# A change to a kernel

A Trainium2 kernel in raw Bass. Each change is traced through the code before it is run; then its result is given, and at the end why.

## The inputs

From the reference program:

~~~python
D_MODEL = 1024
BATCH = 1
SEQ = 256
DEPTH = 2
N_EVEN = (DEPTH + 1) // 2
N_ODD = DEPTH // 2
BLOCK = 128
EPS = 1e-6
MLA_HEADS = 8
MLA_NOPE = 64
MLA_ROPE = 32
MLA_V = 64
MLA_Q_RANK = 256
MLA_KV_RANK = 128
ROPE_THETA = 10000.0
DIL_HEADS = 8
DIL_HD = 64
DIL_PATTERNS = ((128, 1), (512, 4), (2048, 16))
DIFF_HEADS = 4
DIFF_HD = 64
SB_HEADS = 8
SB_HD = 64
REL_BUCKETS = 32
REL_MAX_DIST = 2048
REL_MAPS = 8
D_FF = 2816
N_EXPERTS = 8
TOP_K = 2
D_FF_EXPERT = 3584
MLA_IN = MLA_Q_RANK + MLA_KV_RANK + MLA_ROPE
EVEN_IN = MLA_IN + 3 * DIL_HEADS * DIL_HD
EVEN_MIX = MLA_HEADS * MLA_V + DIL_HEADS * DIL_HD
DIFF_W = DIFF_HEADS * 2 * DIFF_HD
ODD_IN = 3 * DIFF_W + 3 * SB_HEADS * SB_HD
ODD_MIX = DIFF_W + SB_HEADS * SB_HD
kernel_name = 'hybrid_mla_dilated_diff_stickbreak_moe'
F32 = jnp.float32
~~~

The reference program's inputs, by name, type and shape:

~~~text
x: float32 [1, 256, 1024]
c: float32 [1, 1024]
rel_bias: float32 [32, 8]
ada_mix_w: float32 [2, 1024, 3072]
ada_mix_b: float32 [2, 3072]
mix_pre_g: float32 [2, 1024]
mix_post_g: float32 [2, 1024]
ada_ffn_w: float32 [2, 1024, 3072]
ada_ffn_b: float32 [2, 3072]
ffn_pre_g: float32 [2, 1024]
ffn_post_g: float32 [2, 1024]
e_w_in: float32 [1, 1024, 1952]
e_q_norm_g: float32 [1, 256]
e_w_uq: float32 [1, 256, 768]
e_kv_norm_g: float32 [1, 128]
e_w_ukv: float32 [1, 128, 1024]
e_w_out: float32 [1, 1024, 1024]
ffn_w_gate: float32 [1, 1024, 2816]
ffn_w_up: float32 [1, 1024, 2816]
ffn_w_down: float32 [1, 2816, 1024]
o_w_in: float32 [1, 1024, 3072]
diff_lq1: float32 [1, 64]
diff_lk1: float32 [1, 64]
diff_lq2: float32 [1, 64]
diff_lk2: float32 [1, 64]
diff_sub_g: float32 [1, 128]
o_w_out: float32 [1, 1024, 1024]
router_w: float32 [1, 1024, 8]
router_b: float32 [1, 8]
moe_w_gate: float32 [1, 8, 1024, 3584]
moe_w_up: float32 [1, 8, 1024, 3584]
moe_w_down: float32 [1, 8, 3584, 1024]
~~~

## The kernel

This version passes the check below. Parts that the changes do not touch are left out, as marked.

~~~python
import math
from contextlib import ExitStack
import numpy as np
import concourse.bass as bass
from concourse import mybir
F32 = mybir.dt.float32
F32R = mybir.dt.float32r
I32 = mybir.dt.int32
U32 = mybir.dt.uint32
ACT = mybir.ActivationFunctionType
ALU = mybir.AluOpType
AX = mybir.AxisListType
P = 128
D = 1024
S = 256
KT = D // P
# ... lines 17 to 23 left out
D_FF, D_FFE, NE = 2816, 3584, 8
FB = 256
RING = 6
UNIT = 2048
UCOL = UNIT // KT
# ... lines 29 to 34 left out
EVEN_UP0 = GATE0 + 4
EVEN_OUT0 = EVEN_UP0 + 4
DENSE0 = EVEN_OUT0 + 4
DENSE_NB = D_FF // FB
ODD_IN0 = DENSE0 + 3 * DENSE_NB
ODD_OUT0 = ODD_IN0 + 12
MOE0 = ODD_OUT0 + 4
MOE_NB = D_FFE // FB
PIECES = 3 * KT
ACT_PIECES = 15
CREDIT = 8
# ... lines 46 to 80 left out
def build(nc, A, out):
    ctx = ExitStack()
    def sb(name, shape, dt=F32, scope=None):
        return (scope or ctx).enter_context(nc.sbuf_tensor(name, shape, dt))
    def sem(name):
        return ctx.enter_context(nc.semaphore(name))
    ring = [sb(f"ring{i}", [P, UNIT]) for i in range(RING)]
    k_ident, k_ones = sb("k_ident", [P, P]), sb("k_ones", [P, P])
# ... lines 89 to 92 left out
    x_sb = sb("x_sb", [P, 2, D])
    y_sb = sb("y_sb", [P, 2, D])
    xn = sb("xn", [P, 2, D])
    hT = sb("hT", [P, KT, S])
    gate_row = sb("gate_row", [P, D])
    post_row = sb("post_row", [P, D])
    ada_bg = sb("ada_bg", [P, 3 * D])
    ada_w2 = [sb(f"ada_w{i}", [P, D]) for i in range(2)]
    c_col, c_silu = sb("c_col", [P, KT]), sb("c_silu", [P, KT])
# ... lines 102 to 107 stand in the diff
    lam_s, lam_e, lam, sub_scaled = sb("lam_s", [P, 2]), sb("lam_e", [P, 2]), sb("lam", [P, 1]), sb("sub_scaled", [P, 1])
    at = ExitStack()
    ada_fg = sb("ada_fg", [P, 3 * D], scope=at)
    qT, kT = sb("qT", [P, 8, S], scope=at), sb("kT", [P, 8, S], scope=at)
    qT2, kT2 = sb("qT2", [P, 4, S], scope=at), sb("kT2", [P, 4, S], scope=at)
# ... lines 113 to 115 left out
    lat_sq, lat_v = (y_sb[:, c, :].rearrange("p (i t) -> p i t", i=4) for c in range(2))
    lat_t, lat_r = (xn[:, c, :].rearrange("p (i t) -> p i t", i=4) for c in range(2))
# ... lines 118 to 128 left out
    w_hi = [sb(f"w_hi{i}", [P, UNIT], F32R, ff) for i in range(3)]
    w_lo = [sb(f"w_lo{i}", [P, UNIT], F32R, ff) for i in range(3)]
# ... lines 131 to 136 left out
    y_tok = hT_flat.rearrange("p (c d) -> p c d", c=2)
# ... lines 138 to 144 left out
    ps = ctx.enter_context(nc.psum_tensor("ps", [P, 8, 512], F32))
    MOD_BANK, GATE_BANK, XT_BANK = (0, 5, 1, 5), (6, 6, 2, 6), (4, 0, 4, 0)
    bias_dram = nc.dram_tensor("bias_dram", (2, 8, P, TRI), F32, kind="Internal").ap()
    landed = [sem(f"landed{i}") for i in range(RING)]
    consts_in, x_in, rows_in = sem("consts_in"), sem("x_in"), sem("rows_in")
    c_ready = sem("c_ready")
    ada_unit_used, even_unit_used, odd_unit_used = sem("ada_unit_used"), sem("even_unit_used"), sem("odd_unit_used")
    ada_fg_ready, ada_bg_step, ada_bg_ready = sem("ada_fg_ready"), sem("ada_bg_step"), sem("ada_bg_ready")
    ada_bg_in = [sem(f"ada_bg_in{i}") for i in range(2)]
    mod_ps, mod_used, mod_ready, gate_ps, gate_sb = (sem(n) for n in ("mod_ps", "mod_used", "mod_ready", "gate_ps", "gate_sb"))
    c_in, early_in, ada_multiplied = sem("c_in"), sem("early_in"), sem("ada_multiplied")
    rs_var, rs_sqrt, ssq_ready, rs_done = sem("rs_var"), sem("rs_sqrt"), sem("ssq_ready"), sem("rs_done")
    xn_dve, xn_act, xT_ps, hT_dve, hT_act = sem("xn_dve"), sem("xn_act"), sem("xT_ps"), sem("hT_dve"), sem("hT_act")
    dve_chain, act_chain = sem("dve_chain"), sem("act_chain")
    bias_ps, bias_sb, bias_out, bias_in = sem("bias_ps"), sem("bias_sb"), sem("bias_out"), sem("bias_in")
    knope_ps, proj_dve, proj_act = sem("knope_ps"), sem("proj_dve"), sem("proj_act")
    lat_act, lat_ps, lat_ready, rot_ps, rope_ready = sem("lat_act"), sem("lat_ps"), sem("lat_ready"), sem("rot_ps"), sem("rope_ready")
    s_ps, s_free, s_max, p_exp, p_ready, pT_ps, pT_sb, o_ps, o_sb = (
        sem(n) for n in ("s_ps", "s_free", "s_max", "p_exp", "p_ready", "pT_ps", "pT_sb", "o_ps", "o_sb"))
# ... lines 164 to 170 stand in the diff
    class FfnSems:
        def __init__(self, name):
            self.x_hi, self.x_lo = ([sem(f"{name}_{n}{c}") for c in range(2)] for n in ("x_hi", "x_lo"))
            self.w_hi, self.w_lo, self.half_used = (sem(f"{name}_{n}") for n in ("w_hi", "w_lo", "half_used"))
            self.gu, self.silu, self.prod, self.hT_ps, self.h_hi, self.h_lo, self.down = (
                [sem(f"{name}_{n}{c}") for c in range(2)]
                for n in ("gu", "silu", "prod", "hT_ps", "h_hi", "h_lo", "down"))
    dense_s, moe_s = FfnSems("dense"), FfnSems("moe")
    pick_ready, pick_g_ready, pick_gT_ps, pick_gT_sb = sem("pick_ready"), sem("pick_g_ready"), sem("pick_gT_ps"), sem("pick_gT_sb")
    gath_ps, ytok_dve, ytok_act = ([sem(f"{n}{c}") for c in range(2)] for n in ("gath_ps", "ytok_dve", "ytok_act"))
    x_tok_dve, x_tok_act, x_tok_dve1, x_tok_act1 = (sem(n) for n in ("x_tok_dve", "x_tok_act", "x_tok_dve1", "x_tok_act1"))
    x_tok_mul = [sem(f"x_tok_mul{c}") for c in range(2)]
    scat_ps, y_added = sem("scat_ps"), sem("y_added")
    class Chain:
        def __init__(self, eng, s):
            self.eng, self.s, self.n = eng, s, 0
        def mark(self, ins):
            self.n += 1
            return ins.then_inc(self.s, 1)
        def wait(self):
            self.eng.wait_ge(self.s, self.n)
        def link(self, ins):
            self.mark(ins)
            self.wait()
    class Unit:
        def __init__(self, n):
            self.n, self.slot = n, ring[n % RING]
        def wait(self, eng, more_uses=0):
            eng.wait_ge(landed[self.n % RING], 32 * (self.n // RING + 1) + 32 * more_uses)
# ... lines 200 to 208 left out
    def bias_tiles(eng, v):
        src = bias_dram[v, 0, 0, :]
# ... lines 211 to 214 left out
    def rsqrt_act(v, r):
        rs_count["act"] += 1
        nc.scalar.wait_ge(rs_var, rs_count["act"])
        nc.scalar.activation(r, v, ACT.Sqrt).then_inc(rs_sqrt, 1)
    def rsqrt_dve(dve, chain, sums, v, t, r):
# ... lines 220 to 229 left out
        nc.vector.tensor_tensor(r, r, t, ALU.mult).then_inc(rs_done, 1)
# ... lines 231 to 233 left out
    for name, dst in (("neg_suffix", k_neg_suffix), ("neg_ones", k_neg_ones),
                      ("before", k_before), ("causal", k_causal), ("strict", k_strict), ("strict01", k_strict01),
                      ("iota", k_iota), ("cos", k_cos), ("sin", k_sin), ("rot", k_rot), ("vec_cols", vec_g), ("router_cols", rw_sb)):
# ... lines 237 to 253 left out
    def _(sp):
        sp.dma_start(c_col[:], A["c_cols"]).then_inc(c_in, 16)
        def slot_free(n):
# ... lines 257 to 259 left out
            for lo, hi, s, before in ((0, EVEN_IN0, ada_unit_used, 0), (EVEN_IN0, GATE0, even_unit_used, 0),
                                      (GATE0, EVEN_UP0, ada_unit_used, ADA_UNITS), (EVEN_UP0, DENSE0, even_unit_used, 6),
                                      (ODD_IN0, MOE0, odd_unit_used, 0)):
                if lo <= old < hi:
                    sp.wait_ge(s, before + old - lo + 1)
            if DENSE0 <= old < ODD_IN0:
                sp.wait_ge(dense_s.w_lo, CREDIT + old - DENSE0 + 1)
        def load(n, src, k):
            slot_free(n)
            w = src.shape[-1]
            dst = ring[n % RING][:, 0:k * w].rearrange("p (k n) -> p k n", k=k)
            for a in (0, k // 2):
                b = a + k // 2
                sp.dma_start(dst[:, a:b, :], src[:, a:b, :]).then_inc(landed[n % RING], 16)
        def ada(n, u):
            g, kp = u // 4, u % 4
            src = A["ada_w"][0].rearrange("(k p) n -> p k n", p=P)[:, 2 * kp:2 * kp + 2, g * D:(g + 1) * D]
            load(n, src, 2)
        for u in range(ADA_UNITS):
            ada(u, u)
            if u == 2:
                sp.dma_start(x_sb[:], A["x"][0].rearrange("(c p) d -> p c d", p=P)).then_inc(x_in, 16)
# ... lines 282 to 284 left out
        for i in range(4):
            load(EVEN_IN0 + 2 + i, cols(w_in, MLA_IN + i * UCOL), KT)
        for i in range(4):
            ada(GATE0 + i, ADA_UNITS + i)
        load(EVEN_UP0, A["e_w_uq"][0].rearrange("(k p) n -> p k n", p=P), 2)
        load(EVEN_UP0 + 1, A["e_w_ukv"][0].rearrange("p (k n) -> p k n", k=2), 2)
        for i in range(2):
            load(EVEN_UP0 + 2 + i, cols(w_in, MLA_IN + (4 + i) * UCOL), KT)
        sp.wait_ge(bias_sb, 1)
        for i in range(2):
            copies = bias_v[:, i, :].unsqueeze(1).to_broadcast([8, P, TRI])
            sp.dma_start(bias_dram[i], copies).then_inc(bias_out, 16)
        sp.wait_ge(bias_out, 32)
# ... lines 298 to 304 stand in the diff
            down = w_down.rearrange("o (g k p) d -> (o p) g k d", p=P, k=2)
            def free(idx, it):
                sp.wait_ge(lo_done, more + it * 6 + (CREDIT + idx + 1 - RING))
            def gate_up(idx, b, half, it=0):
                r = ring[(u0 + idx) % RING][:].rearrange("p (k n) -> p k n", k=4)
                s = landed[(u0 + idx) % RING]
                c0 = b * FB
                k0 = 4 * half
                src_g, src_u = gate[:, k0:k0 + 4, bass.ds(c0, FB)], up[:, k0:k0 + 4, bass.ds(c0, FB)]
                free(idx, it)
                sp.dma_start(r[:, :, 0:FB], src_g).then_inc(s, 16)
                sp.dma_start(r[:, :, FB:2 * FB], src_u).then_inc(s, 16)
            def down_rows(idx, b, it=0):
                r = ring[(u0 + idx) % RING][:].rearrange("p (k n) -> p k n", k=2)
                s = landed[(u0 + idx) % RING]
                src = down[:, bass.ds(b, 1), :, :].rearrange("p o k d -> p (o k) d")
                free(idx, it)
                for k in range(2):
                    sp.dma_start(r[:, k:k + 1, :], src[:, k:k + 1, :]).then_inc(s, 16)
            def step(s, idx, it=0):
# ... lines 325 to 332 stand in the diff
                step(2 * it + 1, 5, it)
                step(2 * it + 2, 8, it)
# ... lines 335 to 353 stand in the diff
        ada_w_k = A["ada_w"].rearrange("m (k p) n -> m p k n", p=P)
        def sub_layer(m, i, by_act):
            for n in range(PIECES + 1):
                if n < PIECES:
                    g, k = n // KT, n % KT
                    src = ada_w_k[m, :, k:k + 1, g * D:(g + 1) * D].rearrange("m p k n -> (m p) (k n)")
                    if n >= 2:
                        pool.wait_ge(ada_bg_step, 2 * PIECES * i + 2 * (n - 1))
                    nc.gpsimd.dma_start(ada_w2[n % 2][:], src).then_inc(ada_bg_in[n % 2], 16)
                if n >= 1:
# ... lines 364 to 367 left out
                    ck = c_silu[:, k:k + 1].to_broadcast([P, D])
                    done = 2 * PIECES * i + 2 * p
                    if p < by_act:
# ... lines 371 to 373 left out
                        else:
                            nc.gpsimd.tensor_tensor(acc, acc, w, ALU.add).then_inc(ada_bg_step, 2)
                    else:
                        pool.wait_ge(ada_bg_in[p % 2], 8 * PIECES * i + 16 * (p // 2 + 1))
                        if k == 0:
                            nc.gpsimd.tensor_tensor(acc, w, ck, ALU.mult).then_inc(ada_bg_step, 2)
                        else:
                            nc.gpsimd.tensor_tensor(w, w, ck, ALU.mult).then_inc(ada_bg_step, 1)
                            pool.wait_ge(ada_bg_step, done + 1)
                            nc.gpsimd.tensor_tensor(acc, acc, w, ALU.add).then_inc(ada_bg_step, 1)
# ... lines 384 to 391 left out
    def _(pe):
# ... lines 393 to 409 left out
        def gate(m):
            acc = ada_fg if m == 0 else ada_bg
            if m == 0:
                pe.wait_ge(ada_fg_ready, 3)
            for n in range(2):
                last = mm(ps[:, GATE_BANK[m] + n, :], k_ones[:], acc[:, 2 * D + n * 512:2 * D + (n + 1) * 512], start=True, stop=True)
            last.then_inc(gate_ps, 1)
            if m > 0:
                pe.wait_ge(gate_ps, m + 1)
                pe.sem_inc(mod_used, 1)
# ... lines 420 to 433 left out
        def unit(n, k):
            u = Unit(n)
            u.wait(pe)
# ... lines 437 to 460 left out
        for h in range(2):
            w = Unit(EVEN_IN0 + h)
            w.wait(pe)
# ... lines 464 to 469 left out
            last.then_inc(even_unit_used, 1)
        for i in range(4):
            if i == 2:
# ... lines 473 to 475 left out
                mm(ps[:, 2, S:2 * S], k_ones[:], lat_sq[:, 2, :], start=True, stop=True).then_inc(lat_ps, 1)
            features(EVEN_IN0 + 2 + i, 4 + i).then_inc(even_unit_used, 1)
        wq = Unit(EVEN_UP0)
        wq.wait(pe)
# ... lines 480 to 487 left out
        last.then_inc(even_unit_used, 1)
        wkv = Unit(EVEN_UP0 + 1)
        wkv.wait(pe)
# ... lines 491 to 501 left out
        last.then_inc(even_unit_used, 1)
        tokens(EVEN_UP0 + 2, 3, hT).then_inc(even_unit_used, 1)
        pe.wait_ge(proj_dve, 5)
        tokens(EVEN_UP0 + 3, 1, hT).then_inc(even_unit_used, 1)
# ... lines 506 to 521 left out
        def values(i, bank, rows, v, signal=True):
# ... lines 523 to 547 left out
        def out_projection(u0, used):
            for n in range(4):
                tokens(u0 + n, n, oT).then_inc(used, 1)
# ... lines 551 to 557 left out
        def ffn(f, u0, nb, flag=None, e=None, between=None, y_free=None):
            blk0 = 0 if e is None else e * nb
            un0 = 0 if e is None else e * (3 * nb)
            def w_ready(un):
                pe.wait_ge(f.w_hi, un + (CREDIT + 1))
                pe.wait_ge(f.w_lo, un + (CREDIT + 1))
# ... lines 564 to 590 left out
            def down(un, blk, first=False, final=False):
# ... lines 592 to 607 left out
                with_second(pe, flag, lambda: chunk(1).then_inc(f.down[1], 1), [f.down[1]])
                chunk(0).then_inc(f.down[0], 1)
# ... lines 610 to 625 left out
        pe.wait_ge(dense_s.x_hi[0], CREDIT + 1)
        pe.wait_ge(dense_s.x_lo[0], CREDIT + 1)
        ffn(dense_s, DENSE0, DENSE_NB, y_free=lambda: pe.wait_ge(gate_sb, 2))()
# ... lines 629 to 631 left out
        for i in range(12):
# ... lines 633 to 638 left out
            (tokens(ODD_IN0 + i, bank, hT) if i in (4, 5, 10, 11) else features(ODD_IN0 + i, bank)).then_inc(odd_unit_used, 1)
# ... lines 640 to 703 left out
        mm(ps[:, 1, 2 * NE:3 * NE], k_ones[:], r_mask[:, 1, :], start=False, stop=True).then_inc(pos_ps, 1)
# ... lines 705 to 746 left out
        with pe.Fori(0, NE) as e:
            last_flag, flag, next_flag = (flag_at(bass.ds(e + i, 1)) for i in range(3))
            pe.wait_ge(moe_s.h_lo[0], e * MOE_NB + CREDIT)
# ... lines 750 to 752 left out
            last_down = ffn(moe_s, MOE0, MOE_NB, flag, e, between=lambda: scatter(last_flag, e),
# ... lines 754 to 758 left out
        pe.wait_ge(moe_s.h_lo[0], NE * MOE_NB + CREDIT)
        pick_gates_T(NE)
        scatter(flag_at(slice(NE, NE + 1)), NE)
    @block.scalar
    def _(act):
        chain = Chain(act, act_chain)
        do = nc.scalar.activation
        for f in (dense_s, moe_s):
            for s in (f.w_hi, *f.silu, *f.h_hi, *f.x_hi):
                act.sem_inc(s, CREDIT)
        for s in ytok_act:
            act.sem_inc(s, CREDIT)
        for dst, src in EARLY_LOADS:
            act.dma_start(dst, src).then_inc(early_in, 16)
# ... lines 773 to 785 stand in the diff
            act.wait_ge(xT_ps, m + 1)
            act.wait_ge(mod_ready, m + 1)
            for j in (2, 3, 6, 7):
                last = do(hT[:, j, :], ps[:, XT_BANK[m] + j // 2, (j % 2) * S:(j % 2 + 1) * S], ACT.Identity,
                          scale=mod_scale[:, m, j:j + 1], bias=mod_shift[:, m, j:j + 1])
            last.then_inc(hT_act, 1)
        def multiply_pieces(a, b):
            for n in range(a, b):
# ... lines 794 to 796 left out
                do(ada_bg[:, g * D:(g + 1) * D] if k == 0 else w, w, ACT.Copy, scale=c_silu[:, k:k + 1]).then_inc(ada_multiplied, 1)
        act.wait_ge(c_in, 16)
        do(c_silu[:], c_col[:], ACT.Silu).then_inc(c_ready, 1)
        for dst, src in CONST_LOADS:
            act.dma_start(dst, src).then_inc(consts_in, 16)
        act.wait_ge(x_in, 16)
        prenorm(0)
        act.wait_ge(bias_ps, 1)
        do(bias_v, ps[0:8, 1:3, 0:TRI], ACT.Copy).then_inc(bias_sb, 1)
# ... lines 806 to 808 left out
        act.wait_ge(even_unit_used, 2)
# ... lines 810 to 814 left out
        act.wait_ge(even_unit_used, 4)
        do(qT2[:, 2:4, :], ps[:, 5, :], ACT.Copy).then_inc(proj_act, 1)
        rsqrt_act(lat_v[:, 0:2, :], lat_r[:, 0:2, :])
        multiply_pieces(7, 10)
        act.wait_ge(even_unit_used, 6)
        do(kT2[:, 2:4, :], ps[:, 7, :], ACT.Copy).then_inc(proj_act, 1)
        multiply_pieces(10, 12)
        act.wait_ge(even_unit_used, 7)
        do(qT[0:QK, 4:8, :], ps[0:QK, 6:8, :], ACT.Copy).then_inc(proj_act, 1)
        act.wait_ge(knope_ps, 1)
        do(kT[0:NOPE, 4:8, :], ps[0:NOPE, 2:4, :], ACT.Copy).then_inc(proj_act, 1)
        act.wait_ge(even_unit_used, 8)
        do(v1[:, 1, :], ps[:, 2, :], ACT.Copy).then_inc(proj_act, 1)
        multiply_pieces(12, ACT_PIECES)
        act.wait_ge(even_unit_used, 10)
        do(v2[:, :, S:2 * S], ps[:, 1, :], ACT.Copy).then_inc(proj_act, 1)
        SEG = ((0, S), (S, TRI))
        def exps(i, maps):
# ... lines 833 to 835 left out
            for m in range(maps):
                for g, (a, b) in enumerate(SEG):
                    last = do(pr[:, i % 2, m, a:b], sc[:, i % 2, m, a:b], ACT.Exp, bias=nmax[:, i % 2, m, g:g + 1],
                              accum_out=den[:, i % 2, m, g:g + 1])
            last.then_inc(p_exp, 1)
        def pT_copy(i, bank):
            act.wait_ge(pT_ps, i + 1)
            do(pt[:, i % 2, :], ps[:, bank + i % 2, 0:TRI], ACT.Copy).then_inc(pT_sb, 1)
        H0 = DIL_H + MLA_H
        for i in range(H0 + 3):
            if i < H0:
                exps(i, 1)
            if 2 <= i < H0 + 2:
                pT_copy(i - 2, 2)
            if i >= 3:
                h = i - 3
                act.wait_ge(o_ps, h + 1)
# ... lines 853 to 875 stand in the diff
            def hi(t, idx, blk, it=0):
                Unit(u0 + idx).wait(act, uses + it)
                act.wait_ge((f.half_used, f.gu[0], f.down[0])[t], blk + CREDIT)
                do(w_hi[t][:], ring[(u0 + idx) % RING][:], ACT.Copy).then_inc(f.w_hi, 1)
            def silu(blk):
                def chunk(c):
                    act.wait_ge(f.gu[c], blk + (CREDIT + 1))
                    act.wait_ge(f.prod[c], blk + CREDIT)
                    do(g_silu[:, c, :], ps[:, c, 0:FB], ACT.Silu).then_inc(f.silu[c], 1)
                with_second(act, flag, lambda: chunk(1), [f.silu[1]])
                chunk(0)
            def hidden(blk):
                def chunk(c):
                    act.wait_ge(f.hT_ps[c], blk + (CREDIT + 1))
                    act.wait_ge(f.down[c], blk + CREDIT)
                    do(h_hi[:, c, :], ps[:, 2 + c, 0:FB], ACT.Copy).then_inc(f.h_hi[c], 1)
                with_second(act, flag, lambda: chunk(1), [f.h_hi[1]])
                chunk(0)
            def step(s, idx, it=0):
                hi(0, idx, blk0 + s + 1, it)
                silu(blk0 + s)
# ... lines 897 to 904 stand in the diff
            turns = (nb - 2) // 2
            with act.Fori(0, turns) as it:
                step(2 * it + 1, 5, it)
                step(2 * it + 2, 8, it)
            for s in range(1 + 2 * turns, nb - 1):
                step(s, 2 + 3 * s)
# ... lines 911 to 923 stand in the diff
            act.wait_ge(odd_unit_used, i + 1)
            bank = ps[:, i % 8, :]
            if i in (5, 11):
                do((v1 if i == 5 else v2)[:, :, S:2 * S], bank, ACT.Copy).then_inc(proj_act, 1)
            else:
                dst = {1: qT, 3: kT, 7: qT2, 9: kT2}[i]
                do(dst[:, 2:4, :], bank, ACT.Copy, scale=HD ** -0.5 if i == 7 else 1.0).then_inc(proj_act, 1)
        act.wait_ge(lam_sum, 1)
        do(lam_e[:], lam_s[:], ACT.Exp).then_inc(lam_exp, 1)
        for j in range(DIFF_H + 3):
# ... lines 934 to 938 left out
            if j >= 3:
                h = j - 3
                act.wait_ge(o_ps, H0 + h + 1)
                do(latT[:, h, :], ps[:, 6 + h % 2, 0:S], ACT.Copy).then_inc(o_sb, 1)
                act.wait_ge(o_sb, H0 + h + 1)
                do(lat_sq[:, h, :], latT[:, h, :], ACT.Square).then_inc(dn_sq, 1)
        rsqrt_act(lat_v[:, 0:4, :], lat_r[:, 0:4, :])
        for i in range(SB_H + 2):
            if i < SB_H:
# ... lines 948 to 951 left out
                chain.link(do(t, ps[:, i % 2, 0:TRI], ACT.Abs))
                chain.link(do(t, t, ACT.Exp, scale=-1.0))
                do(t, t, ACT.Ln, bias=1.0).then_inc(z_ln, 1)
            if 1 <= i <= SB_H:
                h = i - 1
                act.wait_ge(a_sb, h + 1)
                if h >= 2:
                    act.wait_ge(so_ps, h - 1)
                do(pr[:, h % 2, 0, :], pr[:, h % 2, 1, :], ACT.Exp).then_inc(w_sb, 1)
            if i >= 2:
                h = i - 2
# ... lines 963 to 969 stand in the diff
        def gathered(s, n):
            own, other = ((x_tok_act, x_tok_dve), (x_tok_act1, x_tok_dve1))[s]
            act.wait_ge(gath_ps[s], n + (CREDIT + 1))
            act.wait_ge(moe_s.x_lo[0], n + (CREDIT + s))
            act.wait_ge(moe_s.x_lo[1], n + CREDIT)
            for j in range(4, KT):
                last = do(x_tok[:, j, :], ps[:, 1, (j - 4) * P:(j - 3) * P], ACT.Identity,
# ... lines 977 to 980 left out
            do(x_hi[:, :, s * P:(s + 1) * P], x_tok[:], ACT.Copy).then_inc(moe_s.x_hi[s], 1)
        def gathered_second(flag, n):
            with_second(act, flag, lambda: gathered(1, n), [x_tok_act1, moe_s.x_hi[1]])
        def last_outputs(flag, n):
            act.wait_ge(pick_gT_ps, n + (CREDIT + 1))
            act.wait_ge(scat_ps, n + CREDIT)
            do(pick_gT[:], ps[:, 2, :], ACT.Copy).then_inc(pick_gT_sb, 1)
            def chunk(c):
                act.wait_ge(moe_s.down[c], n * MOE_NB + CREDIT)
                do(y_tok[:, c, 512:D], ps[:, 5 + 2 * c, :], ACT.Copy).then_inc(ytok_act[c], 1)
# ... lines 991 to 995 left out
        gathered(0, 0)
        gathered_second(flag_at(slice(1, 2)), 0)
        with act.Fori(0, NE) as e:
            last_flag, flag, next_flag = (flag_at(bass.ds(e + i, 1)) for i in range(3))
            ffn(moe_s, MOE0, MOE_NB, flag, e, between=lambda: last_outputs(last_flag, e))
# ... lines 1001 to 1008 stand in the diff
        v = nc.vector
        for f in (dense_s, moe_s):
            for s in (f.w_lo, *f.prod, *f.h_lo, *f.x_lo):
# ... lines 1012 to 1020 stand in the diff
            normalise(m)
            v.tensor_scalar(xn[:, 0, :], x_sb[:, 0, :], rs_r[:, 0:1], None, ALU.mult).then_inc(xn_dve, 1)
        def shift_scale(m):
            dve.wait_ge(mod_ps, m + 1)
            o = ps[:, MOD_BANK[m], :]
            v.tensor_tensor(mod_shift[:, m, :], o[:, 0:KT], ada_b_col[:, m, 0:KT], ALU.add)
            chain.link(v.tensor_tensor(mod_scale[:, m, :], o[:, KT:2 * KT], ada_b_col[:, m, KT:2 * KT], ALU.add))
            v.scalar_tensor_tensor(out=mod_scale[:, m, :], in0=mod_scale[:, m, :], scalar=1.0, in1=pre_col[:, m, :],
                                   op0=ALU.add, op1=ALU.mult).then_inc(mod_ready, 1)
        def gate(m):
            dve.wait_ge(gate_ps, m + 1)
            dve.wait_ge(rows_in, 32 * (m + 1))
            o = ps[:, GATE_BANK[m]:GATE_BANK[m] + 2, :].rearrange("p b n -> p (b n)")
            v.tensor_tensor(gate_row[:], o, gate_row[:], ALU.add).then_inc(gate_sb, 1)
            dve.wait_ge(gate_sb, m + 1)
            chain.link(v.tensor_tensor(gate_row[:], gate_row[:], post_row[:], ALU.mult))
# ... lines 1037 to 1044 left out
        def ada(n, u):
            g, kp = u // 4, u % 4
            un = Unit(n)
            un.wait(dve)
            acc = ada_fg[:, g * D:(g + 1) * D]
            for i in range(2):
# ... lines 1051 to 1054 left out
                else:
                    ins = v.scalar_tensor_tensor(out=acc, in0=w, scalar=c_silu[:, k:k + 1], in1=acc, op0=ALU.mult, op1=ALU.add)
# ... lines 1057 to 1070 left out
        dve.wait_ge(even_unit_used, 2)
        chain.link(v.tensor_copy(latT[NOPE:QK, 3, :], ps[NOPE:QK, 3, 0:S]))
        dve.wait_ge(even_unit_used, 3)
# ... lines 1074 to 1082 left out
        dve.wait_ge(even_unit_used, 5)
# ... lines 1084 to 1086 left out
        dve.wait_ge(even_unit_used, 7)
# ... lines 1088 to 1090 left out
        dve.wait_ge(even_unit_used, 8)
# ... lines 1092 to 1102 left out
        v.tensor_tensor(qT[R], qT[R], rope_t[R], ALU.add).then_inc(rope_ready, 1)
        for i in range(2, 4):
            ada(GATE0 + i, ADA_UNITS + i)
        dve.wait_ge(even_unit_used, 9)
# ... lines 1107 to 1109 left out
        def scores(i, b0, biases, scale, first):
# ... lines 1111 to 1113 left out
            for m, b in enumerate(biases):
                last = v.scalar_tensor_tensor(out=sc[:, i % 2, m, :], in0=ps[:, b0 + m, 0:TRI], scalar=scale, in1=b,
                                              op0=ALU.mult, op1=ALU.add)
            last.then_inc(s_free, 1)
            dve.wait_ge(s_free, i + 1)
            for m in range(len(biases)):
                for g, (a, b) in enumerate(SEG):
                    last = v.tensor_reduce(nmax[:, i % 2, m, g:g + 1], sc[:, i % 2, m, a:b], AX.X, ALU.max, negate=True)
            last.then_inc(s_max, 1)
        def normalised(i):
            dve.wait_ge(p_exp, i + 1)
            r = rden[:, i % 2, 0, :]
            chain.link(v.reciprocal(r, den[:, i % 2, 0, :]))
            for g, (a, b) in enumerate(SEG):
                last = v.tensor_scalar(pr[:, i % 2, 0, a:b], pr[:, i % 2, 0, a:b], r[:, g:g + 1], None, ALU.mult)
            last.then_inc(p_ready, 1)
        for i in range(H0 + 1):
            if i < H0:
                if i == 0:
                    dve.wait_ge(bias_in, 32)
                b = bias[:, i, :] if i < DIL_H else k_causal[:]
# ... lines 1135 to 1165 stand in the diff
            def lo(t, idx, it=0):
                dve.wait_ge(f.w_hi, un0 + 6 * it + (idx + CREDIT + 1))
                v.tensor_tensor(w_lo[t][:], ring[(u0 + idx) % RING][:], w_hi[t][:].bitcast(F32), ALU.subtract).then_inc(f.w_lo, 1)
            def product(blk):
                def chunk(c):
                    dve.wait_ge(f.silu[c], blk + (CREDIT + 1))
                    dve.wait_ge(f.hT_ps[c], blk + CREDIT)
                    v.tensor_tensor(prod[:, c, :], ps[:, c, FB:2 * FB], g_silu[:, c, :], ALU.mult).then_inc(f.prod[c], 1)
                with_second(dve, flag, lambda: chunk(1), [f.prod[1]])
                chunk(0)
            def hidden(blk):
                def chunk(c):
                    dve.wait_ge(f.h_hi[c], blk + (CREDIT + 1))
                    v.tensor_tensor(h_lo[:, c, :], ps[:, 2 + c, 0:FB], h_hi[:, c, :].bitcast(F32), ALU.subtract).then_inc(f.h_lo[c], 1)
                with_second(dve, flag, lambda: chunk(1), [f.h_lo[1]])
                chunk(0)
            def step(s, idx, it=0, added=None):
                lo(0, idx, it)
                product(blk0 + s)
                lo(1, idx + 1, it)
                if added:
# ... lines 1187 to 1194 stand in the diff
            turns = (nb - 2) // 2
            with dve.Fori(0, turns) as it:
                step(2 * it + 1, 5, it)
                step(2 * it + 2, 8, it)
            for s in range(1 + 2 * turns, nb - 1):
                step(s, 2 + 3 * s)
# ... lines 1201 to 1212 stand in the diff
            if i in (4, 10):
                v.tensor_copy((v1 if i == 4 else v2)[:, :, 0:S], bank).then_inc(proj_dve, 1)
            elif i == 6:
                v.tensor_scalar(qT2[:, 0:2, :], bank, HD ** -0.5, None, ALU.mult).then_inc(proj_dve, 1)
            else:
                v.tensor_copy({0: qT, 2: kT, 8: kT2}[i][:, 0:2, :], bank).then_inc(proj_dve, 1)
        chain.link(v.tensor_tensor(lam_p[:], lam_in[:, 0::2, :], lam_in[:, 1::2, :], ALU.mult))
        v.tensor_reduce(lam_s[:], lam_p[:], AX.X, ALU.add).then_inc(lam_sum, 1)
        dve.wait_ge(lam_exp, 1)
        v.tensor_scalar(sub_scaled[:], vec_g[:, 3:4], 1.0 - LAM_INIT, None, ALU.mult)
        chain.link(v.scalar_tensor_tensor(out=lam[:], in0=lam_e[:, 0:1], scalar=LAM_INIT, in1=lam_e[:, 1:2],
                                          op0=ALU.add, op1=ALU.subtract))
        def difference(i):
            dve.wait_ge(p_exp, i + 1)
            chain.link(v.reciprocal(rden[:, i % 2, :, :], den[:, i % 2, :, :]))
            chain.link(v.tensor_scalar(rden[:, i % 2, 1, :], rden[:, i % 2, 1, :], lam[:], None, ALU.mult))
            for g, (a, b) in enumerate(SEG):
                chain.mark(v.tensor_scalar(pr[:, i % 2, 1, a:b], pr[:, i % 2, 1, a:b], rden[:, i % 2, 1, g:g + 1], None, ALU.mult))
            chain.wait()
# ... lines 1232 to 1245 left out
        v.scalar_tensor_tensor(out=oT[:, 0:4, :], in0=latT[:, 0:4, :], scalar=sub_scaled[:], in1=lat_r[:, 0:4, :],
                               op0=ALU.mult, op1=ALU.mult).then_inc(dn_done, 1)
        for i in range(SB_H + 1):
            if i < SB_H:
# ... lines 1250 to 1252 left out
                chain.link(v.scalar_tensor_tensor(out=sc[:, i % 2, 0, :], in0=ps[:, i % 2, 0:TRI], scalar=0.0, in1=sc[:, i % 2, 1, :],
                                                  op0=ALU.max, op1=ALU.add))
                v.tensor_tensor(sc[:, i % 2, 0, :], sc[:, i % 2, 0, :], k_strict01[:], ALU.mult).then_inc(z_sp, 1)
            if i >= 1:
                h = i - 1
                dve.wait_ge(a_ps, h + 1)
# ... lines 1259 to 1266 stand in the diff
        v.memset(two_chunks[:], 0)
        v.memset(y_sb[:], 0.0).then_inc(y_added, 1)
        dve.wait_ge(y_added, 1)
        chain.link(v.tensor_tensor(r_log[:], ps[:, 0, 0:2 * NE].rearrange("p (c n) -> p c n", c=2),
                                   rb_row[:].unsqueeze(1).to_broadcast([P, 2, NE]), ALU.add))
        for c in range(2):
            chain.mark(v.max(r_max[:, c, :], r_log[:, c, :]))
        chain.wait()
        for c in range(2):
            chain.mark(v.max_index(r_idx[:, c, :], r_max[:, c, :], r_log[:, c, :]))
        v.tensor_tensor(r_e[:], r_max[:, :, 1], r_max[:, :, 0], ALU.subtract).then_inc(router_sub, 1)
        chain.wait()
        chain.link(v.tensor_copy(r_idxf[:], r_idx[:]))
        for c in range(2):
            for m, mask in enumerate((r_m0, r_m1)):
                chain.mark(v.tensor_scalar(mask[:, c, :], k_iota[:, 0:NE], r_idxf[:, c, m:m + 1], None, ALU.is_equal))
        chain.wait()
        v.tensor_tensor(r_mask[:], r_m0[:], r_m1[:], ALU.add).then_inc(router_mask, 1)
        dve.wait_ge(router_exp, 1)
        chain.link(v.tensor_scalar(r_w0[:], r_e[:], 1.0, None, ALU.add))
# ... lines 1287 to 1290 left out
        chain.wait()
# ... lines 1292 to 1294 left out
        chain.wait()
        dve.wait_ge(router_mask, 1)
        dve.wait_ge(pos_ps, 1)
        chain.mark(v.scalar_tensor_tensor(out=slot_of[:, :, 1:1 + NE], in0=ps[:, 1, 0:2 * NE].rearrange("p (c n) -> p c n", c=2),
                                          scalar=1.0, in1=r_mask[:], op0=ALU.add, op1=ALU.mult))
        chain.mark(v.tensor_scalar(two_chunks[0:1, 1:1 + NE], ps[0:1, 1, 2 * NE:3 * NE], P + 0.5, None, ALU.is_gt))
        chain.wait()
        v.tensor_scalar(slot_of[:], slot_of[:], -1.0, None, ALU.add).then_inc(route_ready, 1)
# ... lines 1303 to 1312 left out
        def gathered(s, n):
            own, other = ((x_tok_dve, x_tok_act), (x_tok_dve1, x_tok_act1))[s]
            dve.wait_ge(gath_ps[s], n + (CREDIT + 1))
            dve.wait_ge(moe_s.x_lo[0], n + (CREDIT + s))
            dve.wait_ge(moe_s.x_lo[1], n + CREDIT)
            t = x_tok[:, 0:4, :]
            v.tensor_tensor(t, ps[:, 0, :].rearrange("p (j n) -> p j n", j=4), mod_scale[:, 3, 0:4].unsqueeze(2).to_broadcast([P, 4, P]),
                            ALU.mult).then_inc(x_tok_mul[s], 1)
            dve.wait_ge(x_tok_mul[s], n + 1)
            v.tensor_tensor(t, t, mod_shift[:, 3, 0:4].unsqueeze(2).to_broadcast([P, 4, P]), ALU.add).then_inc(own, 1)
            dve.wait_ge(own, n + 1)
            dve.wait_ge(other, n + 1)
            dve.wait_ge(moe_s.x_hi[s], n + (CREDIT + 1))
            v.tensor_tensor(x_lo[:, :, s * P:(s + 1) * P], x_tok[:], x_hi[:, :, s * P:(s + 1) * P].bitcast(F32),
                            ALU.subtract).then_inc(moe_s.x_lo[s], 1)
        def gathered_second(flag, n):
            with_second(dve, flag, lambda: gathered(1, n), [x_tok_mul[1], x_tok_dve1, moe_s.x_lo[1]])
        def last_outputs(flag, n):
            def chunk(c):
                dve.wait_ge(moe_s.down[c], n * MOE_NB + CREDIT)
                dve.wait_ge(scat_ps, n + CREDIT)
                v.tensor_copy(y_tok[:, c, 0:512], ps[:, 4 + 2 * c, :]).then_inc(ytok_dve[c], 1)
            with_second(dve, flag, lambda: chunk(1), [ytok_dve[1]])
            chunk(0)
        def add_scattered(n):
            dve.wait_ge(scat_ps, n + (CREDIT + 1))
            dve.wait_ge(y_added, n + 1)
            for c in range(2):
                last = v.tensor_tensor(y_sb[:, c, :], ps[:, 4 + 2 * c:6 + 2 * c, :].rearrange("p b n -> p (b n)"), y_sb[:, c, :], ALU.add)
# ... lines 1342 to 1344 left out
        picks(slice(1, 2))
        gathered(0, 0)
        gathered_second(flag_at(slice(1, 2)), 0)
        with dve.Fori(0, NE) as e:
            last_flag, flag, next_flag = (flag_at(bass.ds(e + i, 1)) for i in range(3))
            last_picks(e, bass.ds(e, 1))
            picks(bass.ds(e + 2, 1))
            ffn(moe_s, MOE0, MOE_NB, flag, e, between=lambda: last_outputs(last_flag, e), added=lambda: add_scattered(e))
            gathered(0, e + 1)
            gathered_second(next_flag, e + 1)
        last_picks(NE, slice(NE, NE + 1))
# ... lines 1356 to 1362 stand in the diff
    from concourse.bass_utils import run_bass_kernel_spmd
    nc = bacc.Bacc("TRN2", target_bir_lowering=False, num_devices=1)
    arrays = {name: np.ascontiguousarray(inputs[name]) for name in _INS}
    for name, mix, ffn in (("ada_w", "ada_mix_w", "ada_ffn_w"), ("ada_b", "ada_mix_b", "ada_ffn_b"),
                           ("pre_g", "mix_pre_g", "ffn_pre_g"), ("post_g", "mix_post_g", "ffn_post_g")):
# ... lines 1368 to 1387 left out
~~~

## The check

Each version is built for the chip and then run in the instruction-level simulator with its race detector on. The run must end, and the outputs must be finite and agree with the reference within bounds. A version can fail by a data race, a semaphore race, a deadlock, NaN or inf, wrong values, a read of memory that it has not written, or a refusal by the build. The simulator fills memory that was never written with NaN and refuses most reads of bytes that still belong to an earlier tile.

## Change 1, to the kernel above

~~~diff
--- before.py
+++ after.py
@@ -102,6 +102,7 @@
     ada_b_col, pre_col = sb("ada_b_col", [P, 4, 16]), sb("pre_col", [P, 4, KT])
     mod_scale, mod_shift = sb("mod_scale", [P, 4, KT]), sb("mod_shift", [P, 4, KT])
     ssq, rs_v, rs_t, rs_r = (sb(n, [P, 2]) for n in ("ssq", "rs_v", "rs_t", "rs_r"))
+    y_ssq, table = sb("y_ssq", [P, 2, 4]), sb("table", [P, 1])
     vec_g = sb("vec_g", [P, 4])
     rw_sb, rb_row = sb("rw_sb", [P, KT, NE]), sb("rb_row", [P, NE])
     lam_in, lam_p = sb("lam_in", [P, 4, HD]), sb("lam_p", [P, 2, HD])
@@ -164,7 +165,7 @@
     z_ps, z_ln, z_sp, a_ps, a_sb, w_sb, so_ps, so_sb = (
         sem(n) for n in ("z_ps", "z_ln", "z_sp", "a_ps", "a_sb", "w_sb", "so_ps", "so_sb"))
     dn_sq, dn_ps, dn_done, lam_sum, lam_exp = sem("dn_sq"), sem("dn_ps"), sem("dn_done"), sem("lam_sum"), sem("lam_exp")
-    yo_ps, y_dve, y_act, y_sq = sem("yo_ps"), sem("y_dve"), sem("y_act"), sem("y_sq")
+    y_gated, y_squared, y_half = sem("y_gated"), sem("y_squared"), sem("y_half")
     x_new, out_done = sem("x_new"), sem("out_done")
     router_ps, router_sub, router_exp, router_mask, pos_ps, route_ready = (
         sem(n) for n in ("router_ps", "router_sub", "router_exp", "router_mask", "pos_ps", "route_ready"))
@@ -298,7 +299,7 @@
         bias_tiles(sp, 0)
         for i in range(4):
             load(EVEN_OUT0 + i, cols(A["e_w_out"][0], i * UCOL), KT)
-        def ffn_loads(u0, nb, w_gate, w_up, w_down, lo_done, e=None):
+        def ffn_loads(u0, nb, w_gate, w_up, w_down, lo_done, older, e=None):
             more = 0 if e is None else e * (3 * nb)
             gate = w_gate.rearrange("o (k p) f -> (o p) k f", p=P)
             up = w_up.rearrange("o (k p) f -> (o p) k f", p=P)
@@ -325,8 +326,11 @@
                 gate_up(idx, s + 1, 0, it)
                 gate_up(idx + 1, s + 1, 1, it)
                 down_rows(idx + 2, s, it)
+            older(1)
             gate_up(0, 0, 0)
+            older(2)
             gate_up(1, 0, 1)
+            older(6)
             step(0, 2)
             turns = (nb - 2) // 2
             with sp.Fori(0, turns) as it:
@@ -335,19 +339,19 @@
             for s in range(1 + 2 * turns, nb - 1):
                 step(s, 2 + 3 * s)
             down_rows(3 * nb - 1, nb - 1)
-        sp.wait_ge(even_unit_used, 6 + DENSE0 - EVEN_UP0)
-        ffn_loads(DENSE0, DENSE_NB, A["ffn_w_gate"], A["ffn_w_up"], A["ffn_w_down"], dense_s.w_lo)
+        ffn_loads(DENSE0, DENSE_NB, A["ffn_w_gate"], A["ffn_w_up"], A["ffn_w_down"], dense_s.w_lo,
+                  lambda i: sp.wait_ge(even_unit_used, 6 + DENSE0 - EVEN_UP0 - 6 + i))
         for i in range(12):
             load(ODD_IN0 + i, cols(wo_in, i * UCOL), KT)
         for i in range(4):
             load(ODD_OUT0 + i, cols(A["o_w_out"][0], i * UCOL), KT)
-        sp.wait_ge(odd_unit_used, MOE0 - ODD_IN0)
         with sp.Fori(0, NE) as e:
             ex = [A[n][0][bass.ds(e, 1)] for n in ("moe_w_gate", "moe_w_up", "moe_w_down")]
-            ffn_loads(MOE0, MOE_NB, *ex, moe_s.w_lo, e)
-        sp.wait_ge(x_new, 8)
-        sp.dma_start(out[0].rearrange("(c p) d -> p c d", p=P), x_sb[:]).then_inc(out_done, 16)
-        sp.wait_ge(out_done, 16)
+            ffn_loads(MOE0, MOE_NB, *ex, moe_s.w_lo, lambda i: sp.wait_ge(odd_unit_used, MOE0 - ODD_IN0 - 6 + i), e)
+        for c in range(2):
+            sp.wait_ge(x_new, 7 + c)
+            sp.dma_start(out[0, c * P:(c + 1) * P, :], x_sb[:, c, :]).then_inc(out_done, 16)
+        sp.wait_ge(out_done, 32)
     @block.gpsimd
     def _(pool):
         pool.wait_ge(c_ready, 1)
@@ -773,13 +777,15 @@
         def load_rows(m):
             act.dma_start(gate_row[:], A["ada_b"][m:m + 1, 2 * D:3 * D].partition_broadcast(P)).then_inc(rows_in, 16)
             act.dma_start(post_row[:], A["post_g"][m:m + 1, :].partition_broadcast(P)).then_inc(rows_in, 16)
-        def sum_squares(src):
+        def sqrt_table():
+            do(table[:], k_ones[:, 0:1], ACT.Sqrt)
+        def prenorm(m):
             for c in range(2):
-                last = do(xn[:, c, :], src[:, c, :], ACT.Square, accum_out=ssq[:, c:c + 1])
+                if m > 0:
+                    act.wait_ge(x_new, 2 * (m - 1) + c + 1)
+                last = do(xn[:, c, :], x_sb[:, c, :], ACT.Square, accum_out=ssq[:, c:c + 1])
             last.then_inc(ssq_ready, 1)
             rsqrt_act(rs_v[:], rs_r[:])
-        def prenorm(m):
-            sum_squares(x_sb)
             act.wait_ge(rs_done, rs_count["act"])
             do(xn[:, 1, :], x_sb[:, 1, :], ACT.Copy, scale=rs_r[:, 1:2]).then_inc(xn_act, 1)
         def modulated(m):
@@ -853,23 +859,22 @@
                 rows = slice(64 * (h % 2), 64 * (h % 2) + HD)
                 chunk = 4 + h // 2 if h < DIL_H else (h - DIL_H) // 2
                 do(oT[rows, chunk, :], ps[rows, 4 + h % 2, 0:S], ACT.Copy).then_inc(o_sb, 1)
-        def out_half(used, n0):
-            for n in (1, 3):
+        def out_squares(used, n0, after=None):
+            sqrt_table()
+            for n in range(4):
                 act.wait_ge(used, n0 + n + 1)
-                last = do(y_sb[:, :, n * UCOL:(n + 1) * UCOL], ps[:, n, :], ACT.Copy)
-            last.then_inc(y_act, 1)
-        def residual(m):
-            sum_squares(y_sb)
-            act.wait_ge(x_new, 2 * (m + 1))
+                for c in range(2):
+                    last = do(xn[:, c, n * UCOL:(n + 1) * UCOL], ps[:, n, c * UCOL:(c + 1) * UCOL], ACT.Square,
+                              accum_out=y_ssq[:, c, n:n + 1])
+                last.then_inc(y_squared, 1)
+                if after:
+                    after(n)
+            rsqrt_act(rs_v[:], rs_r[:])
         def next_input(m):
-            act.wait_ge(y_dve, m)
-            act.wait_ge(y_act, m)
-            residual(m - 1)
+            act.wait_ge(y_gated, m)
             load_rows(m)
             prenorm(m)
             modulated(m)
-        out_half(even_unit_used, 10)
-        next_input(1)
         def ffn(f, u0, nb, flag=None, e=None, between=None):
             blk0 = 0 if e is None else e * nb
             uses = 0 if e is None else e * (3 * nb // RING)
@@ -897,8 +902,9 @@
                 hi(1, idx + 1, blk0 + s + 1, it)
                 hidden(blk0 + s)
                 hi(2, idx + 2, blk0 + s, it)
-            hi(0, 0, blk0)
-            hi(1, 1, blk0)
+            if e is not None:
+                hi(0, 0, blk0)
+                hi(1, 1, blk0)
             if between:
                 between()
             step(0, 2)
@@ -911,13 +917,23 @@
             silu(blk0 + nb - 1)
             hidden(blk0 + nb - 1)
             hi(2, 3 * nb - 1, blk0 + nb - 1)
+        def first_weights(n):
+            if n < 2:
+                Unit(DENSE0 + n).wait(act)
+                do(w_hi[n][:], ring[(DENSE0 + n) % RING][:], ACT.Copy).then_inc(dense_s.w_hi, 1)
+        out_squares(even_unit_used, 10, first_weights)
+        next_input(1)
         act.wait_ge(hT_dve, 2)
         act.wait_ge(hT_act, 2)
         do(x_hi[:], hT[:], ACT.Copy).then_inc(dense_s.x_hi[0], 1)
         ffn(dense_s, DENSE0, DENSE_NB)
+        sqrt_table()
         act.wait_ge(dense_s.down[0], CREDIT + DENSE_NB)
         act.wait_ge(dense_s.down[1], CREDIT + DENSE_NB)
-        do(y_sb[:, 1, :], ps[:, 6:8, :], ACT.Copy).then_inc(y_act, 1)
+        do(xn[:, 0, :], ps[:, 4:6, :], ACT.Square, accum_out=ssq[:, 0:1]).then_inc(y_squared, 1)
+        act.wait_ge(y_half, 1)
+        do(xn[:, 1, :], ps[:, 6:8, :], ACT.Square, accum_out=ssq[:, 1:2]).then_inc(ssq_ready, 1)
+        rsqrt_act(rs_v[:], rs_r[:])
         bias_tiles(act, 1)
         next_input(2)
         for i in range(1, 12, 2):
@@ -963,7 +979,7 @@
                 act.wait_ge(so_ps, h + 1)
                 rows = slice(64 * (h % 2), 64 * (h % 2) + HD)
                 do(oT[rows, 4 + h // 2, :], ps[rows, 6 + h % 2, 0:S], ACT.Copy).then_inc(so_sb, 1)
-        out_half(odd_unit_used, 12)
+        out_squares(odd_unit_used, 12)
         next_input(3)
         act.wait_ge(router_sub, 1)
         do(r_e[:], r_e[:], ACT.Exp).then_inc(router_exp, 1)
@@ -1001,8 +1017,12 @@
             gathered(0, e + 1)
             gathered_second(next_flag, e + 1)
         last_outputs(flag_at(slice(NE, NE + 1)), NE)
+        sqrt_table()
         act.wait_ge(y_added, NE + 2)
-        residual(3)
+        for c in range(2):
+            last = do(y_tok[:, c, :], y_sb[:, c, :], ACT.Square, accum_out=ssq[:, c:c + 1])
+        last.then_inc(ssq_ready, 1)
+        rsqrt_act(rs_v[:], rs_r[:])
     @block.vector
     def _(dve):
         chain = Chain(dve, dve_chain)
@@ -1012,9 +1032,10 @@
                 dve.sem_inc(s, CREDIT)
         for s in ytok_dve:
             dve.sem_inc(s, CREDIT)
-        def normalise(m):
-            dve.wait_ge(ssq_ready, ssq_count[0] + 1)
-            ssq_count[0] += 1
+        def normalise(m, ready=False):
+            if not ready:
+                ssq_count[0] += 1
+                dve.wait_ge(ssq_ready, ssq_count[0])
             rsqrt_dve(dve, chain, [(ssq[:], D, rs_v[:])], rs_v[:], rs_t[:], rs_r[:])
         ssq_count = [0]
         def prenorm(m):
@@ -1135,31 +1156,32 @@
                 scores(i, i % 2, [b], (HD if i < DIL_H else QK) ** -0.5, 0)
             if i >= 1:
                 normalised(i - 1)
-        def out_half(used, n0):
-            for n in (0, 2):
+        def gated_columns(used, n0, squared, after=None):
+            for n in range(4):
                 dve.wait_ge(used, n0 + n + 1)
-                last = v.tensor_copy(y_sb[:, :, n * UCOL:(n + 1) * UCOL], ps[:, n, :])
-            last.then_inc(y_dve, 1)
-        def residual(m):
-            normalise(m)
+                dve.wait_ge(y_squared, squared + n + 1)
+                w = slice(n * UCOL, (n + 1) * UCOL)
+                last = v.tensor_tensor(y_sb[:, :, w], ps[:, n, :].rearrange("p (c n) -> p c n", c=2),
+                                       gate_row[:, w].unsqueeze(1).to_broadcast([P, 2, UCOL]), ALU.mult)
+                if n == 3:
+                    last.then_inc(y_gated, 1)
+                if after:
+                    after(n)
+        def residual(m, gated, parts):
+            if parts:
+                chain.link(v.tensor_reduce(ssq[:], y_ssq[:], AX.X, ALU.add))
+            normalise(m, ready=parts)
+            dve.wait_ge(y_gated, m + 1)
             for c in range(2):
-                chain.mark(v.scalar_tensor_tensor(out=y_sb[:, c, :], in0=y_sb[:, c, :], scalar=rs_r[:, c:c + 1], in1=gate_row[:],
-                                                  op0=ALU.mult, op1=ALU.mult))
-            chain.wait()
-            for c in range(2):
-                v.tensor_tensor(x_sb[:, c, :], x_sb[:, c, :], y_sb[:, c, :], ALU.add).then_inc(x_new, 1)
+                v.scalar_tensor_tensor(out=x_sb[:, c, :], in0=gated[:, c, :], scalar=rs_r[:, c:c + 1], in1=x_sb[:, c, :],
+                                       op0=ALU.mult, op1=ALU.add).then_inc(x_new, 1)
             dve.wait_ge(x_new, 2 * (m + 1))
         def next_input(m):
-            dve.wait_ge(y_dve, m)
-            dve.wait_ge(y_act, m)
-            residual(m - 1)
+            residual(m - 1, y_sb, m != 2)
             prenorm(m)
             shift_scale(m)
             modulated(m)
-            gate(m)
         gate(0)
-        out_half(even_unit_used, 10)
-        next_input(1)
         def ffn(f, u0, nb, flag=None, e=None, between=None, added=None):
             blk0 = 0 if e is None else e * nb
             un0 = 0 if e is None else e * (3 * nb)
@@ -1187,8 +1209,9 @@
                     added()
                 hidden(blk0 + s)
                 lo(2, idx + 2, it)
-            lo(0, 0)
-            lo(1, 1)
+            if e is not None:
+                lo(0, 0)
+                lo(1, 1)
             if between:
                 between()
             step(0, 2, added=added)
@@ -1201,12 +1224,24 @@
             product(blk0 + nb - 1)
             hidden(blk0 + nb - 1)
             lo(2, 3 * nb - 1)
+        def first_weights(n):
+            if 1 <= n < 3:
+                dve.wait_ge(dense_s.w_hi, CREDIT + n)
+                v.tensor_tensor(w_lo[n - 1][:], ring[(DENSE0 + n - 1) % RING][:], w_hi[n - 1][:].bitcast(F32),
+                                ALU.subtract).then_inc(dense_s.w_lo, 1)
+        gated_columns(even_unit_used, 10, 0, first_weights)
+        next_input(1)
         dve.wait_ge(dense_s.x_hi[0], CREDIT + 1)
         v.tensor_tensor(x_lo[:], hT[:], x_hi[:].bitcast(F32), ALU.subtract).then_inc(dense_s.x_lo[0], 1)
+        gate(1)
         ffn(dense_s, DENSE0, DENSE_NB)
         dve.wait_ge(dense_s.down[0], CREDIT + DENSE_NB)
-        v.tensor_copy(y_sb[:, 0, :], ps[:, 4:6, :].rearrange("p b n -> p (b n)")).then_inc(y_dve, 1)
+        dve.wait_ge(dense_s.down[1], CREDIT + DENSE_NB)
+        v.tensor_tensor(y_sb[:, 1, :], ps[:, 6:8, :].rearrange("p b n -> p (b n)"), gate_row[:], ALU.mult).then_inc(y_half, 1)
+        dve.wait_ge(y_squared, 5)
+        v.tensor_tensor(y_sb[:, 0, :], ps[:, 4:6, :].rearrange("p b n -> p (b n)"), gate_row[:], ALU.mult).then_inc(y_gated, 1)
         next_input(2)
+        gate(2)
         for i in range(0, 12, 2):
             dve.wait_ge(odd_unit_used, i + 1)
             bank = ps[:, i % 8, :]
@@ -1259,8 +1294,9 @@
                 if h >= 2:
                     dve.wait_ge(w_sb, h - 1)
                 v.tensor_tensor(pr[:, h % 2, 1, :], ps[:, 2 + h % 2, 0:TRI], k_strict[:], ALU.add).then_inc(a_sb, 1)
-        out_half(odd_unit_used, 12)
+        gated_columns(odd_unit_used, 12, 5)
         next_input(3)
+        gate(3)
         dve.wait_ge(router_ps, 1)
         v.memset(slot_of[:], 0.0)
         v.memset(gate_of[:], 0.0)
@@ -1356,7 +1392,10 @@
         last_outputs(flag_at(slice(NE, NE + 1)), NE)
         add_scattered(NE)
         dve.wait_ge(y_added, NE + 2)
-        residual(3)
+        for c in range(2):
+            last = v.tensor_tensor(xn[:, c, :], y_sb[:, c, :], gate_row[:], ALU.mult)
+        last.then_inc(y_gated, 1)
+        residual(3, xn, False)
     ctx.close()
 def kernel(**inputs):
     import concourse.bacc as bacc
~~~

### Trace

1. Hunks in order.
- Tiles: `y_ssq` [P,2,4] and `table` [P,1] are added.
- Semaphores: `yo_ps`, `y_dve`, `y_act`, `y_sq` give way to `y_gated`, `y_squared`, `y_half`.
- SP: `ffn_loads` gets `older(i)`, so ring units load earlier; the final store becomes two DMAs.
- ACT: `sqrt_table`, a new `prenorm`, `out_squares` (banks 0-3, `xn` as scrap), and `first_weights` writing `w_hi[0..1]`. The dense end squares banks 4-7 and the final squares go into `y_tok`.
- DVE: `normalise(ready)`, `gated_columns`, a new `residual`, `gate(m)` taken out of `next_input`, `first_weights` writing `w_lo[0..1]`, and changed dense and MoE ends.

2. Space grows by 36 bytes per partition before padding, which is small. `table` is output only. Its source `k_ones` is a constant load; the first `sqrt_table` on ACT comes after the attention waits on `o_ps`, and PE multiplied by `k_ones` in the latent norms before that. PE's wait on the constants is left out.

3. Ring reuse for dense. EVEN_OUT0 = EVEN_UP0+4 and DENSE0 = EVEN_OUT0+4, so DENSE0-EVEN_UP0 = 8 and `older(i)` waits for 8+i.
- Unit DENSE0 takes the slot of DENSE0-6 = EVEN_UP0+2, whose use makes `even_unit_used` 6+3 = 9: `older(1)` = 9.
- `older(2)` = 10 covers EVEN_UP0+3.
- `older(6)` = 14 covers all four output units before `step(0, 2)`.

`free(0)` needs `lo_done` >= 8+1-6 = 3, met by the initial 8. Index 6 needs 9, the first real `w_lo`. No slot is overwritten early.

4. Ring reuse for MoE. MOE0-ODD_IN0 = 16, so the waits are 11, 12, 16. MOE0-6 = ODD_IN0+10, whose use gives 11. Inside the `Fori` the waits repeat with a static value and pass at once on later trips. The argument order `lo_done, older, e` agrees with both calls.

5. Does `first_weights` deadlock? On ACT, n=0 waits for unit DENSE0 to land; that load needs 9 uses, reached before output unit 0. SP's earlier loads of EVEN_OUT wait on DVE's `ada_unit_used` for the first two units and on PE's uses for the last two, all made before the output projection. PE's four `tokens` calls show no wait on ACT or DVE between them. DVE at n=1 waits for `w_hi` >= 9 and at n=2 for 10; ACT makes these after its n=0 and n=1. ACT never waits on DVE inside the loop, so it moves. The dense `ffn` skips these pieces through `if e is not None`, so the totals stay unchanged.

6. Do the early `w_hi`, `w_lo` writes hit live attention tiles? `w_hi` is in scope `ff`, and some attention tiles are in `at`, which may share bytes. Each `w` tile is 8 KiB. If both scopes start at one base, the four early tiles cover 0-16 KiB and 24-40 KiB. In `at`: `ada_fg` 0-12, `qT` 12-20, `kT` 20-28, `qT2` 28-32, `kT2` 32-36, then unseen tiles. The first five were last read by PE before the output projection, if PE's `gate(0)` stands there as DVE's does; ACT and DVE are behind `used` 11 or 12. Only `oT`, still read for n=1..3, would be at risk. Its line is left out; nothing printed puts it in those bytes.

7. Bank use in the output. ACT reads bank n after `used` n0+n+1 and increments `y_squared`; DVE waits `squared + n + 1` before reading the same bank. The Trainium skill's PSUM page says even two reads by different engines in one bank and quadrant collide; this wait separates them. Counts: even 1-4, dense 5, odd with base 5 gives 6-9. PE rewrites banks 0-3 at m=1 and 3 through `XT_BANK` 0, fed by `xn`, which comes after `x_new`.

8. Dense end. ACT squares 4-5 while DVE multiplies 6-7. Then ACT waits `y_half` 1 and reads 6-7; DVE waits `y_squared` 5 and reads 4-5. Neither wait precedes the increment the other needs, and both engines waited for both `down` semaphores. Each DVE op has one PSUM input, which is legal.

9. `ssq_ready` counts: prenorm 0 gives 1; residual 0 uses `y_ssq`; prenorm 1 gives 2; dense 3; prenorm 2 gives 4; residual 2 uses `y_ssq`; prenorm 3 gives 5; final 6. DVE counts only where `ready` is false: `m != 2` makes residual(1) wait, and residual(3) passes False. They agree. Each `rsqrt_act` on ACT has its `rsqrt_dve` in the same order.

10. `y_ssq` to `ssq`: `gated_columns` waited for all four `y_squared`, so the reduce reads finished sums, and `chain.link` waits before `rsqrt_dve`. The next ACT write to `ssq[:, 0:1]` follows `x_new`, which follows that use. The odd layer's `y_ssq` writes come far after.

11. `y_gated`: even 1, dense 2, odd 3, MoE 4. `residual(m)` waits m+1 and ACT's `next_input(m)` waits m. `load_rows(m)` overwrites `gate_row` only after the last gated product; VectorE is strict FIFO, as the TensorE page states for its queue, and the DRAIN text says the next op does not start until the pipe empties. `post_row` was last read in `gate(m-1)`, closed by its chain.

12. `gate(1)` moved behind `x_lo`. PE's dense `ffn` passes `y_free` at `gate_sb` 2. DVE reaches `gate(1)` after `x_hi`, which needs only `hT`, and before `product`. PE's first gate/up work needs `x_lo`, already made. No cycle shows, and banks 6-7 stay held by `y_free`. `gate(2)` and `gate(3)` keep their old place.

13. `xn` and `x_sb`. Scrap squares in `xn` precede `prenorm`'s write by way of `y_squared`, DVE and `x_new`. ACT squares `x_sb[:, 0, :]` at `x_new` 2(m-1)+1 while DVE works on chunk 1: disjoint. In odd, `lat_r` in `xn` is read for `oT` before the projection. `y_sb` aliases are also past by then; PE's wait on `dn_done` is unseen.

14. Final part. After `y_added` NE+2, ACT reads `y_sb` and writes `y_tok`, whose last reader is the scatter behind that count. DVE reads `y_sb` and writes `xn`, then adds with `rs_r`. SP waits 7 and 8 and stores each chunk, then waits 32, the full count. The algebra x + r·(y·gate) is unchanged, and the squares are of the ungated y.

15. Removed `y_dve`, `y_act`, `y_sq`, `yo_ps`: every printed use is replaced; unprinted uses cannot be checked.

16. No fault follows from the printed lines. The riskiest access is the early `w_lo` write beside PE's read of `oT`; `dve.wait_ge(used, n0 + n + 1)` covers everything before the projection, and only an unseen placement of `oT` could spoil it, which would be a data race. The forecast is a pass.

Verdict before the run: it passes the check (chance of passing: 77 in 100).

### Result

The version passed the check.

## Why change 1 passed

A near version failed with a data race:

~~~text
PsumBankConflict: PSUM bank conflict (core 0): Activation READ(ps) and the earlier DVE READ(ps) both use PSUM bank 0, partitions 0-31, and nothing orders them: the earlier instruction is DVE instruction #160 and engine Activation is only synchronized with DVE instructions through #157.
Prior Instruction I-4666 : DVE TensorTensor wait:S[even_unit_used]>=11 out=[dt.float32@y_sb_set:[[2048, 128], [1024, 2], [1, 256]]] in=[dt.float32@ps_set:[[4096, 128], [1, 512]], dt.float32@gate_row_set:[[1024, 128], [0, 2], [1, 256]]] op=AluOpType.mult 
[cut]
~~~

From that version to this one (the hunks that bear on the fault; 4 others are left out):

~~~diff
--- before.py
+++ after.py
@@ -166,5 +166,5 @@
         sem(n) for n in ("z_ps", "z_ln", "z_sp", "a_ps", "a_sb", "w_sb", "so_ps", "so_sb"))
     dn_sq, dn_ps, dn_done, lam_sum, lam_exp = sem("dn_sq"), sem("dn_ps"), sem("dn_done"), sem("lam_sum"), sem("lam_exp")
-    y_gated = sem("y_gated")
+    y_gated, y_squared, y_half = sem("y_gated"), sem("y_squared"), sem("y_half")
     x_new, out_done = sem("x_new"), sem("out_done")
     router_ps, router_sub, router_exp, router_mask, pos_ps, route_ready = (
@@ -867,13 +867,8 @@
                     last = do(xn[:, c, n * UCOL:(n + 1) * UCOL], ps[:, n, c * UCOL:(c + 1) * UCOL], ACT.Square,
                               accum_out=y_ssq[:, c, n:n + 1])
-                if n == 3:
-                    last.then_inc(ssq_ready, 1)
+                last.then_inc(y_squared, 1)
                 if after:
                     after(n)
             rsqrt_act(rs_v[:], rs_r[:])
-        def output_squares(src, dst):
-            for c in range(2):
-                last = do(dst[:, c, :], src(c), ACT.Square, accum_out=ssq[:, c:c + 1])
-            last.then_inc(ssq_ready, 1)
         def next_input(m):
             act.wait_ge(y_gated, m)
@@ -936,5 +931,7 @@
         act.wait_ge(dense_s.down[0], CREDIT + DENSE_NB)
         act.wait_ge(dense_s.down[1], CREDIT + DENSE_NB)
-        output_squares(lambda c: ps[:, 4 + 2 * c:6 + 2 * c, :], xn)
+        do(xn[:, 0, :], ps[:, 4:6, :], ACT.Square, accum_out=ssq[:, 0:1]).then_inc(y_squared, 1)
+        act.wait_ge(y_half, 1)
+        do(xn[:, 1, :], ps[:, 6:8, :], ACT.Square, accum_out=ssq[:, 1:2]).then_inc(ssq_ready, 1)
         rsqrt_act(rs_v[:], rs_r[:])
         bias_tiles(act, 1)
@@ -1157,7 +1157,8 @@
             if i >= 1:
                 normalised(i - 1)
-        def gated_columns(used, n0, after=None):
+        def gated_columns(used, n0, squared, after=None):
             for n in range(4):
                 dve.wait_ge(used, n0 + n + 1)
+                dve.wait_ge(y_squared, squared + n + 1)
                 w = slice(n * UCOL, (n + 1) * UCOL)
                 last = v.tensor_tensor(y_sb[:, :, w], ps[:, n, :].rearrange("p (c n) -> p c n", c=2),
@@ -1234,5 +1230,5 @@
                 v.tensor_tensor(w_lo[n - 1][:], ring[(DENSE0 + n - 1) % RING][:], w_hi[n - 1][:].bitcast(F32),
                                 ALU.subtract).then_inc(dense_s.w_lo, 1)
-        gated_columns(even_unit_used, 10, first_weights)
+        gated_columns(even_unit_used, 10, 0, first_weights)
         next_input(1)
         dve.wait_ge(dense_s.x_hi[0], CREDIT + 1)
@@ -1242,5 +1238,7 @@
         dve.wait_ge(dense_s.down[0], CREDIT + DENSE_NB)
         dve.wait_ge(dense_s.down[1], CREDIT + DENSE_NB)
-        gated_output(lambda c: ps[:, 4 + 2 * c:6 + 2 * c, :].rearrange("p b n -> p (b n)"), y_sb)
+        v.tensor_tensor(y_sb[:, 1, :], ps[:, 6:8, :].rearrange("p b n -> p (b n)"), gate_row[:], ALU.mult).then_inc(y_half, 1)
+        dve.wait_ge(y_squared, 5)
+        v.tensor_tensor(y_sb[:, 0, :], ps[:, 4:6, :].rearrange("p b n -> p (b n)"), gate_row[:], ALU.mult).then_inc(y_gated, 1)
         next_input(2)
         gate(2)
@@ -1297,5 +1295,5 @@
                     dve.wait_ge(w_sb, h - 1)
                 v.tensor_tensor(pr[:, h % 2, 1, :], ps[:, 2 + h % 2, 0:TRI], k_strict[:], ALU.add).then_inc(a_sb, 1)
-        gated_columns(odd_unit_used, 12)
+        gated_columns(odd_unit_used, 12, 5)
         next_input(3)
         gate(3)
~~~

The easiest place to break is the output projection, where ScalarE squares a PSUM bank and VectorE multiplies that same bank by `gate_row`. In the near version both waited only on `used`. Its message names a DVE TensorTensor, `wait:S[even_unit_used]>=11`, reading `ps` and `gate_row`, and an Activation read of bank 0 that nothing orders. The DVE side is `gated_columns` at n=0; the Activation side is cut and is likely the Square of `ps[:, n, ...]` in `out_squares`.

The rule is in the message and in the Trainium skill's PSUM page: two engines on one bank and quadrant collide, reads against reads included.

Now `last.then_inc(y_squared, 1)` follows both squares of bank n, and `dve.wait_ge(y_squared, squared + n + 1)` precedes the product: 1 to 4 in the even layer, 6 to 9 in the odd one. The dense end swaps halves: ACT takes banks 4-5 while DVE takes 6-7, then `y_half` and `y_squared` 5 release the other pair. The printed lines of the near version's dense end show no such order either; the body of its `gated_output` is not printed, and the message is about bank 0 only.

The kernel before the change was protected by splitting banks: ACT copied 1 and 3, DVE 0 and 2; at the dense end ACT took 6-7 and DVE 4-5.

On a chip. No chip run of this version is shown, and a pass in the simulator leaves that open.

The trace in hindsight. The forecast was right. Step 7 decided it and step 8 did the dense half; their counts hold.

Step 11 is too strong: "the next op does not start until the pipe empties". The VectorE page adds that an op that is not held starts earlier.

Step 13 is false for one write: "by way of `y_squared`". The dense square into `xn[:, 1, :]` signals `ssq_ready`.

Step 16 named the `w_lo` write beside `oT` as riskiest; the near run broke on bank 0. Steps 6, 13 and 16 lean on left-out lines. The pass settles for the simulator the doubt about `oT` bytes and the unseen `dn_done` wait.

To carry over. When a change makes ScalarE and VectorE both read the same matmul output in PSUM, check for a semaphore between the two readers in each bank; a shared wait on the matmul does not order them.
